# A change to a kernel

A Trainium2 kernel in Tile. Each change is traced through the code before it is run; then its result is given, and at the end why.

## The inputs

From the reference program:

~~~python
D_MODEL = 1024
BATCH = 1
SEQ = 256
DEPTH = 1
NSA_HEADS = 8
NSA_GROUPS = 2
NSA_HPG = NSA_HEADS // NSA_GROUPS
HEAD_DIM = 64
NSA_DIM = NSA_HEADS * HEAD_DIM
NSA_KV_DIM = NSA_GROUPS * HEAD_DIM
CMP_BLOCK = 32
CMP_STRIDE = 16
CMP_HIDDEN = 256
SEL_BLOCK = 64
SEL_TOPN = 16
WINDOW = 512
Q_BLOCK = 128
SEL_Q_BLOCK = 32
FORCE_BONUS = 1.0e4
ATTN_SCALE = HEAD_DIM ** -0.5
RWKV_HEADS = 8
RWKV_HEAD_DIM = 64
RWKV_DIM = RWKV_HEADS * RWKV_HEAD_DIM
LORA_W = 64
LORA_A = 64
LORA_G = 128
RWKV_GN_EPS = 64e-5
N_BUCKETS = 32
MAX_DISTANCE = 128
PEER_HEADS = 8
N_KEYS = 128
N_EXPERTS = N_KEYS * N_KEYS
PEER_KEY_DIM = 128
PEER_HALF = PEER_KEY_DIM // 2
PEER_TOPK = 16
PEER_TOKEN_BLOCK = 128
ALPHA = (2.0 * DEPTH) ** 0.25
BETA = (8.0 * DEPTH) ** -0.25
LN_EPS = 1e-5
NEG = -1e30
RWKV_COLS = 3 * RWKV_DIM + LORA_W + LORA_A + LORA_G
IN_SIZES = (NSA_DIM,) + (NSA_KV_DIM,) * 6 + (3 * NSA_HEADS, RWKV_COLS, 2 * D_MODEL)
D_IN = int(sum(IN_SIZES))
~~~

The reference program's inputs, by name, type and shape:

~~~text
x: float32 [1, 256, 1024]
ln_in_g: float32 [1024]
ln_in_b: float32 [1024]
rel_bias: float32 [32, 8]
w_in: float32 [1, 1024, 5144]
token_mu: float32 [1, 1792]
cmp_pos: float32 [1, 2, 32, 64]
cmp_w1: float32 [1, 2, 2048, 256]
cmp_b1: float32 [1, 2, 256]
cmp_w2: float32 [1, 2, 256, 64]
cmp_b2: float32 [1, 2, 64]
rwkv_w0: float32 [1, 512]
rwkv_w2: float32 [1, 64, 512]
rwkv_a0: float32 [1, 512]
rwkv_a2: float32 [1, 64, 512]
rwkv_g2: float32 [1, 128, 512]
rwkv_k_k: float32 [1, 512]
rwkv_k_a: float32 [1, 512]
rwkv_r_k: float32 [1, 8, 64]
rwkv_lnx_g: float32 [1, 512]
rwkv_lnx_b: float32 [1, 512]
w_o_nsa: float32 [1, 512, 1024]
w_o_rwkv: float32 [1, 512, 1024]
w_out: float32 [1, 1024, 1024]
ln_mix_g: float32 [1, 1024]
ln_mix_b: float32 [1, 1024]
peer_w_query: float32 [1, 1024, 1024]
peer_sub_keys: float32 [1, 8, 2, 128, 64]
peer_u: float32 [1, 16384, 1024]
peer_v: float32 [1, 16384, 1024]
ln_ffn_g: float32 [1, 1024]
ln_ffn_b: float32 [1, 1024]
~~~

## The kernel

This version passes the check below. Parts that the changes do not touch are left out, as marked.

~~~python
import math
from contextlib import ExitStack
import numpy as np
import concourse.bass as bass
import concourse.tile as tile
from concourse import mybir
from concourse._compat import with_exitstack
F32 = mybir.dt.float32
F32R = mybir.dt.float32r
BF16 = mybir.dt.bfloat16
I32 = mybir.dt.int32
U8 = mybir.dt.uint8
U32 = mybir.dt.uint32
AF = mybir.ActivationFunctionType
OP = mybir.AluOpType
AX = mybir.AxisListType
S, D, P = 256, 1024, 128
NT = S // P
KD = D // P
NP = 4
D_IN = 5144
ALPHA = 2.0 ** 0.25
LN_EPS = 1e-5
GN_EPS = 64e-5
NEG = -1e30
DEC = -math.exp(-0.5)
GC0 = 0.044715
GC1 = math.sqrt(2.0 / math.pi)
LEVELS = 7
NG, NT2 = 7, 4
AHEAD = 2
SIDE0, SIDE1 = 5.95, 1.8
N1 = 100
US = 76
HC, AHEADC = 5, 4
LAG = 5
RET1 = [124, 133, 141, 152, 162, 167, 181]
VB, VH, VL, SPENT = 4, 2, 2, 1
# ... lines 39 to 42 left out
C_LO, C_G, C_K, C_R, C_V, C_KC, C_VC, C_Q, C_KS, C_KW, C_MG = 0, 1, 2, 6, 10, 14, 15, 16, 20, 21, 22
N_CH = 38
PRM = ["w0", "a0", "k_k", "k_a", "lnx_g", "lnx_b", "r_k"]
CA = [("ident", 128), ("prm", 44), ("lnT", 32), ("iota", 128)]
CBK = [("bones", 128), ("cen", 128), ("lora", 512), ("g2", 512)]
CBF = [("lvl", LEVELS * 128), ("scan1", NP * 129)]
CC0 = [("flip", 128), ("pos", 32), ("cw2", 256), ("rbd", 32), ("sum4", 32)]
CCK = [("cm31", 1), ("gsel", 8), ("CB", 256)]
CD = [("sk", 1024)]
PACKS = [("ca", CA), ("cb", CBK), ("cbf", CBF), ("cc0", CC0), ("cc", CCK), ("cd", CD)]
def _tables():
# ... lines 54 to 69 left out
    c["sum4"] = np.tile(np.eye(32, dtype=np.float32), (4, 1))
    c["iota"] = np.tile(np.arange(P, dtype=np.float32), (P, 1))
    return c
def _buckets(d):
    d = np.maximum(d, 0)
    large = 16 + (np.log(np.maximum(d, 1).astype(np.float32) / np.float32(16))
                  / np.float32(math.log(128 / 16)) * np.float32(16)).astype(np.int32)
    return np.where(d < 16, d, np.minimum(large, 31))
def layout(inp):
# ... lines 79 to 132 left out
    s_, t_ = np.arange(P)[:, None], np.arange(P)[None, :]
# ... lines 134 to 139 left out
    o["neg1"] = np.tile(np.where(d >= 0, 0.0, NEG).astype(np.float32), (8, 1))
# ... lines 141 to 152 left out
def body(ctx: ExitStack, tc: tile.TileContext, I: dict, out: bass.AP, dbg=None, mark=lambda n: None):
    nc = tc.nc
    V, A, G, T, SY = nc.vector, nc.scalar, nc.gpsimd, nc.tensor, nc.sync
    def pool(stack, name, side):
        return stack.enter_context(tc.tile_pool(name=name, bufs=1, side=side, reuse_waits="tile"))
# ... lines 158 to 161 left out
    ps = ctx.enter_context(tc.tile_pool(name="psum", bufs=1, space=bass.MemoryType.PSUM))
    dr = ctx.enter_context(tc.tile_pool(name="dram", bufs=1, space=bass.MemoryType.DRAM))
    PSB = {"A": 2, "B": 3, "C": 2, "D": 1}
    def psum(shape, name, tag="C"):
        return ps.tile(shape, F32, name=name, tag=tag, bufs=PSB[tag])
    def gblk(shape, name, dt=F32):
        return bk.tile(shape, dt, name=name, tag="g", bufs=NG)
    def tmp(shape, name, bufs=2, dt=F32):
        return sb.tile(shape, dt, name=name, tag="t_" + name, bufs=bufs)
    def ktmp(shape, name, bufs=2):
        return kp.tile(shape, F32, name=name, tag="t_" + name, bufs=bufs)
    def bcast(ap, shape):
        return ap.to_broadcast(shape)
    def t2(shape, name, dt=F32):
        return sb.tile(shape, dt, name=name, tag="t2", bufs=NT2)
    def rt(shape, name):
        return sb.tile(shape, F32, name=name, tag="r_" + name)
    xs = []
    for ti in range(NT):
        x = sb.tile([P, D], F32, name="x", tag="t4", bufs=2)
        (SY, A)[ti].dma_start(x, I["x"][ti * P:(ti + 1) * P, :])
        xs.append(x)
    cs = {}
    def load_pack(name):
        items = dict(PACKS)[name]
        w = sum(n for _, n in items) + (256 if name == "cbf" else 0)
        if name == "cc0":
            t = sb.tile([P, w], F32, name=name, tag="t4", bufs=2)
        else:
            t = gblk([P, w], name) if name == "cbf" else {"ca": kp, "cd": bk}.get(name, cp).tile([P, w], F32, name=name)
        SY.dma_start(t, I[name])
        if name == "cbf":
            r = t
            t = cp.tile([P, w - 256], BF16, name="masks")
            A.activation(t, r[:, 0:w - 256], AF.Copy)
            amask = cp.tile([P, 256], U8, name="amask")
# ... lines 198 to 211 left out
    pr = {n: prm[:, 14 + 4 * i:18 + 4 * i] for i, n in enumerate(PRM)}
    b2k = prm[:, 42:43]
    lnT = cs["lnT"].rearrange("p (a k) -> p a k", a=4)
    def ln_params(i):
        t = gblk([P, 2, D], "lnp")
        SY.dma_start(t, bass.AP(tensor=I["ln"].tensor, offset=I["ln"].offset + 2 * i * D,
                                ap=[[0, P], [D, 2], [1, D]]))
        return t
    res, last = {}, {}
    def ln_stats(xin, mv):
        st = ktmp([P, 2, 6], "lnst")
        xv = xin.rearrange("p (c f) -> p c f", c=2)
        for c in range(2):
            V.bn_stats(st[:, c, :], xv[:, c, :])
        V.bn_aggr(mv, st)
    def layer_norm(xin, o):
        mv = ktmp([P, 2], "lnmv")
        ln_stats(xin, mv)
        rs = ktmp([P, 1], "lnrs")
        V.tensor_scalar(rs, mv[:, 1:2], LN_EPS, None, op0=OP.add)
        last["sqrt"] = A.activation(rs, rs, AF.Sqrt)
        V.reciprocal(rs, rs)
        V.tensor_scalar(o, xin, mv[:, 0:1], rs, op0=OP.subtract, op1=OP.mult)
    def copy(i, o, s):
        A.activation(o, s, AF.Copy)
    def transpose_to(dst, src, n, name, tag="C"):
        for k0 in range(0, n, 4):
            m = min(4, n - k0)
            p = psum([P, 4, P], name, tag)
            for k in range(m):
                T.transpose(p[:, k, :], src(k0 + k), ident)
            copy(k0 // 4, dst[:, k0:k0 + m, :], p[:, :m, :])
    def ln_transpose(xn, dst, li):
        for k0 in range(0, KD, 4):
            p = psum([P, 4, P], "pt")
            for k in range(4):
                T.transpose(p[:, k, :], xn[:, (k0 + k) * P:(k0 + k + 1) * P], ident)
            for k in range(4):
                g_, b_ = lnT[:, li, k0 + k:k0 + k + 1], lnT[:, li + 1, k0 + k:k0 + k + 1]
                if k0:
                    V.tensor_scalar(dst[:, k0 + k, :], p[:, k, :], g_, b_, op0=OP.mult, op1=OP.add)
                else:
                    A.activation(dst[:, k0 + k, :], p[:, k, :], AF.Identity, scale=g_, bias=b_)
    mark('ln_in')
    def split(hl, w, eng, hi=None):
        if hi is V:
            V.tensor_copy(hl[0], w)
        else:
            last["hi"] = A.activation(hl[0], w, AF.Copy)
        last["lo", eng] = ins = eng.tensor_tensor(hl[1], w, hl[0].bitcast(F32), op=OP.subtract)
        return ins
    def split_chunk(w, eng, hi_eng=None):
        hl = gblk([P, 2, KD, P], "hl", F32R)
        split((hl[:, 0], hl[:, 1]), w, eng, hi_eng)
        return hl[:, 0], hl[:, 1]
    hs = []
    hd_ = dr.tile([NT, P, D], F32, name="hd")
    for ti in range(NT):
# ... lines 270 to 275 left out
        h = kp.tile([P, D], F32, name=f"h{ti}", tag=f"h{ti}")
# ... lines 277 to 281 left out
    h32 = [sb.tile([P, KD, P], F32, name="h32", tag="t4", bufs=2) for _ in range(NT)]
    for n, (k0, ti) in enumerate(((0, 0), (0, 1), (4, 0), (4, 1))):
# ... lines 284 to 296 left out
    def section(n):
        cur[0] = n
        mark(n)
    def tick():
        for n, g in list(streams):
            mark(n)
            if next(g, streams) is streams:
                streams.remove((n, g))
        mark(cur[0])
    def proj_chunk(p, hi, lo):
        for k in range(KD):
            T.matmul(p, hi[:, k, :], hTh[:, k, :], start=k == 0, stop=False)
            T.matmul(p, hi[:, k, :], hTl[:, k, :], start=False, stop=False)
            T.matmul(p, lo[:, k, :], hTh[:, k, :], start=False, stop=k == KD - 1)
    def proj_pair(j, eng):
        if j < 2:
            wa = wa_pre[j]
        else:
            wa = gblk([P, 2, KD, P], "wa")
            SY.dma_start(wa, I["wa"][j])
        p = psum([P, 2, S], "pp", "A")
        for c in range(2):
            proj_chunk(p[:, c, :], *(split_chunk(wa[:, c], eng[c]) if j else hl_pre[c]))
            tick()
        return p
    section('proj_rw')
    LOG = sb.tile([P, 2, S], F32, name="LOG", tag="LOG")
    KRV = [[sb.tile([P, 4, P], F32, name=f"{n}{ti}", tag=f"{n}{ti}") for n in ("KT", "RT", "VT")]
           for ti in range(NT)]
    for j in range(7):
# ... lines 327 to 332 left out
        z = sb.tile([P, 2, S + 1], F32, name="z", tag=f"r_Tm{j % 2}")
        V.memset(z[:, :, 0:1], 0.0)
        A.activation(z[:, :, 1:], p, AF.Copy)
        d = sb.tile([P, 2, S], F32, name="zd", tag=f"r_Mm{j % 2}")
# ... lines 337 to 348 left out
    ASB = [cp.tile([P, 4, 2, 2, P], F32, name=f"ASB{g}") for g in range(2)]
    for g in range(2):
        G.memset(ASB[g].rearrange("p a b c d -> p (a b c d)"), 0.0)
    AR = cp.tile([P, 4, 2, P], F32, name="AR")
    hp0 = cp.tile([P, 14], F32, name="hp0")
# ... lines 354 to 358 left out
    def c4(ap, n=P):
        return bcast(ap[:, :, None], [P, 4, n])
    def by_channel(ti, o, i, name):
        if ti:
            for c in range(4):
                A.activation(o[:, c, :], i[:, c, :], AF.Copy, scale=pr[name][:, c:c + 1])
        else:
            V.tensor_mul(o, i, c4(pr[name]))
    def square(ti, o, i):
        if ti:
            A.activation(o, i, AF.Square)
        else:
            V.tensor_mul(o, i, i)
    def head_sums(src):
        p = psum([P, 8], "hs", "B")
        for c in range(4):
            T.matmul(p[:, 2 * c:2 * c + 2], src[:, c, :], bones[:, 0:P:64], start=True, stop=True)
        return p
    def head_spread(ti, r8, w):
        w4 = w.rearrange("p c (h d) -> p c h d", h=2)
        r4 = bcast(r8.rearrange("p (c h) -> p c h", h=2)[:, :, :, None], [P, 4, 2, 64])
        if ti:
            A.activation(w4, r4, AF.Copy)
        else:
            V.tensor_copy(w4, r4)
        p = psum([P, 4, P], "hb", "B")
        for c in range(4):
            T.transpose(p[:, c, :], w[:, c, :], ident)
        return p
    def rwkv(ti, st_prev):
# ... lines 389 to 413 left out
        L = rt([P, 4, 129], "L")
# ... lines 415 to 434 left out
        sq = sb.tile([P, 4, P], F32, name="sq", tag="r_Usb")
# ... lines 436 to 448 left out
        V.scalar_tensor_tensor(k2, k2, 1.0, K, op0=OP.add, op1=OP.mult)
# ... lines 450 to 452 left out
        BK = sb.tile([P, 2, 4, P], F32, name="BK", tag="bk")
# ... lines 454 to 469 left out
        Vn = sb.tile([P, 4, P], F32, name="Vn", tag="r_aa")
# ... lines 471 to 479 left out
        heads = [[(2 * g + i // 2, i % 2) for i in range(4)] for g in range(2)]
# ... lines 481 to 492 left out
        def lvl(l):
            return bcast(cs["lvl"][:, None, l * P:(l + 1) * P], [P, 4, P])
# ... lines 495 to 531 left out
        W = [sb.tile([P, 4, 64], F32, name=f"W{g}", tag=f"r_Z{g}") for g in range(2)]
# ... lines 533 to 561 left out
        if ti == 0:
            BKn = [sb.tile([P, 4, P], F32, name=f"BKn{q}", tag=f"r_Tm{q}") for q in range(2)]
# ... lines 564 to 570 left out
            st = cp.tile([P, 4, P], F32, name="state")
# ... lines 572 to 604 left out
    def rwkv0():
        for r in rwkv(0, None):
            res["rw"] = r
            yield
# ... lines 609 to 617 left out
    rb = cp.tile([32, 8], F32, name="rb")
# ... lines 619 to 621 left out
    oh2 = sb.tile([P, NT, 4, P], F32, name="oh2", tag="t4", bufs=2)
    SY.dma_start(oh2, I["oh2"])
    CB = cs["CB"].rearrange("p (t h n) -> p t h n", t=NT, h=8)
    rbd, pos = cs["rbd"], cs["pos"].rearrange("p (a b) -> p a b", a=2)
    cw2 = cs["cw2"].rearrange("p (a b c) -> p a b c", a=2, b=2)
    cb2 = cp.tile([P, 64], F32, name="cb2")
    SY.dma_start(cb2, bass.AP(tensor=I["cb2"].tensor, offset=I["cb2"].offset, ap=[[0, P], [1, 64]]))
    pb = psum([8, 512], "pb")
    T.matmul(pb, rb, oh1, start=True, stop=True)
    ext = t2([8, 512], "ext")
    V.tensor_add(ext, pb, neg1)
    extd = dr.tile([8, 512], F32, name="extd")
    G.dma_start(extd, ext)
    BH = cp.tile([P, 8, 256], F32, name="BH")
# ... lines 636 to 642 left out
    for ti in range(NT):
        pc = psum([P, 16, 8], "pcb")
# ... lines 645 to 648 left out
    def plain_pair(j, name, short=False):
        p = proj_pair(j, (G, G))
        t = t2([P, 2, S], name) if short else sb.tile([P, 2, S], F32, name=name, tag=name)
        copy(j, t, p)
        return t
    section('proj_nsa')
    CC = plain_pair(C_KC // 2, "CC", True)
    section('cmp')
    p4 = psum([P, 512], "pc1", "D")
    def cmp_in(kv):
        X = t2([P, 16, 2, 16], "X")
# ... lines 660 to 684 left out
    QT = []
# ... lines 686 to 691 left out
    for ti in range(NT):
# ... lines 693 to 695 left out
    KK = sb.tile([P, 2, 2, S], F32, name="KK", tag="KK")
# ... lines 697 to 705 left out
    VN = sb.tile([P, NT, 256], F32, name="VN", tag="VN")
    for ti in range(NT):
# ... lines 708 to 720 left out
    GTt = sb.tile([24, S], F32, name="GTt", tag="GTt")
    copy(0, GTt, p[0:24, :])
    load_pack("cd")
    sk = cs["sk"].rearrange("p (a b) -> p a b", a=8)
# ... lines 725 to 735 left out
    V.tensor_scalar(u2, u2, GC0, 1.0, op0=OP.mult, op1=OP.add)
    V.tensor_mul(u2, u2, u)
    A.activation(u2, u2, AF.Tanh, scale=GC1)
    V.scalar_tensor_tensor(u, u2, 1.0, u, op0=OP.add, op1=OP.mult)
# ... lines 740 to 742 left out
    HT = t2([P, 4, 32], "HT")
# ... lines 744 to 749 left out
    kcT = cp.tile([P, 2, 16], F32, name="kcT")
# ... lines 751 to 754 left out
    HV = t2([P, 2, 4, 32], "HV")
# ... lines 756 to 760 left out
    V.scalar_tensor_tensor(vt, pv, 0.5, cb2, op0=OP.mult, op1=OP.add)
    VC = cp.tile([P, 4, 2, 64], F32, name="VC")
# ... lines 763 to 766 left out
    ident8 = cp.tile([P, P], F32, name="ident8")
    A.activation(ident8, ident, AF.Copy, scale=8.0)
# ... lines 769 to 775 left out
        V.tensor_scalar(gt, gt, 0.5, 0.5, op0=OP.mult, op1=OP.add)
# ... lines 777 to 785 left out
        V.tensor_reduce(cmx, lc, axis=AX.X, op=OP.max)
        V.tensor_sub(lc, lc, bcast(cmx[:, :, None], [P, 8, 16]))
        A.activation(lc, lc, AF.Exp)
        V.tensor_reduce(cmx, lc, axis=AX.X, op=OP.add)
# ... lines 790 to 850 left out
    TG = [[(sb if ti else kp).tile([P, 8, P], F32, name=f"TG{ti}{q}", tag=f"TG1{q}" if ti else f"h{q}") for q in range(2)]
          for ti in range(NT)]
    def gates():
        section('gates')
        for j in range(8):
            p = proj_pair(C_MG // 2 + j, (G, V))
            for ti in range(NT):
                A.activation(TG[ti][j // 4][:, 2 * (j % 4):2 * (j % 4) + 2, :], p[:, :, ti * P:(ti + 1) * P], AF.Tanh, scale=0.5)
    def merge(ti, y):
        def load(name, n):
            r = []
            for q in range(2):
                t = gblk([P, 2, D], name)
                SY.dma_start(t, I[name][:, 4 * n + 2 * q:4 * n + 2 * q + 2, :])
                r.append(t)
            return r
        wo = load("wo", 0)
        yield
        mT = sb.tile([P, 8, P], F32, name="mT", tag="t4", bufs=2)
        for side in range(2):
            ys = y(side)
            nxt = load("wout" if side else "wo", 1 - side)
            for jg in range(2):
                p = psum([P, 4, P], "pm")
                for j in range(4):
                    for c in range(4):
                        T.matmul(p[:, j, :], wo[c // 2][:, c % 2, (4 * jg + j) * P:(4 * jg + j + 1) * P],
                                 ys[:, c, :], start=c == 0, stop=c == 3)
                j4 = slice(4 * jg, 4 * jg + 4)
                m = t2([P, 4, P], "m2") if side else mT[:, j4, :]
                V.scalar_tensor_tensor(m, TG[ti][side][:, j4, :], 1.0, p, op0=OP.add, op1=OP.mult)
# ... lines 882 to 885 left out
        h = kp.tile([P, D], F32, name=f"h{ti}", tag=f"h{ti}")
        SY.dma_start(h, hd_[ti])
        A.activation(h, h, AF.Copy, scale=ALPHA)
        for n in range(2):
            if n == 0:
                nxt = load("wout", 1)
            p = psum([P, 512], "pm")
            for k in range(KD):
                last["wout"] = T.matmul(p, mT[:, k, :], wo[k // 4].rearrange("p a d -> p (a d)")[:, k % 4 * 512:k % 4 * 512 + 512],
                                        start=k == 0, stop=k == KD - 1)
            V.scalar_tensor_tensor(h[:, n * 512:(n + 1) * 512], p, 0.5, h[:, n * 512:(n + 1) * 512],
                                   op0=OP.mult, op1=OP.add)
# ... lines 898 to 901 left out
        yield h, lp
    def merged(ti, h, lp, xT):
        ln_transpose(h, xT, 2)
        for n, op in enumerate((OP.mult, OP.add)):
            (V if ti else G).tensor_tensor(h, h, lp[:, n, :], op=op)
        return h
    def tables(ti, p):
        f = {n: p.tile([P, 8, 16], U32 if n == "ID" else F32, name=f"{n}{ti}") for n in ("GATE", "ID", "I1", "I2", "H")}
        f["ti"] = ti
        return f
    wq = {}
    def load_queries(q):
        wq[q] = gblk([P, 2, KD, P], "wq")
        SY.dma_start(wq[q], I["wq"][:, 2 * q:2 * q + 2, :, :])
    def scores(p, xT, hd):
        pq = psum([P, P], "pr")
        for k in range(KD):
            T.matmul(pq, wq[hd // 2][:, hd % 2, k, :], xT[:, k, :], start=k == 0, stop=k == KD - 1)
        qs = p.tile([P, P], F32, name="qs", tag="qs", bufs=1)
        A.activation(qs, pq, AF.Copy)
        sc = p.tile([P, 2, P], F32, name="sc", tag="sc", bufs=2 if p is sb else 4)
        if hd % 2 == 0 and hd < 6:
            load_queries(hd // 2 + 1)
        for p_ in range(2):
            pc = psum([P, P], "pr")
            r = slice(64 * p_, 64 * p_ + 64)
            last["scores"] = T.matmul(pc, qs[r, :], sk[r, hd, :], start=True, stop=True)
            A.activation(sc[:, p_, :], pc, AF.Copy)
        return sc
    def top_experts(p, f, sc, hd):
        def rtmp(shape, name, bufs=2, dt=F32):
            return p.tile(shape, dt, name=name, tag="t_" + name, bufs=bufs)
        halves = hd == 0 and f["ti"] == 0
        tv = rtmp([P, 2, 16], "tv")
        tix = rtmp([P, 2, 16], "tix", 2, U32)
        top = rtmp([P, 16], "top")
        pos = rtmp([P, 2, 16], "posn", 2, U32)
        pf = rtmp([P, 2, 16], "pf")
        cf = rtmp([P, 136], "cand", 1)
        tf = rtmp([P, 2, 17], "tf")
        iota = cs["iota"][:, None, 0:17]
        def lookup(r, first, width, q):
            n = r.stop - r.start
            e = rtmp([P, 16, 17], "eq", 2 if p is sb else 1)[:, r, 0:width]
            V.tensor_tensor(e, bcast(pf[:, q, r, None], [P, n, width]), bcast(iota[:, :, 0:width], [P, n, width]),
                            op=OP.is_equal)
            V.tensor_mul(e, e, bcast(tf[:, q, None, first:first + width], [P, n, width]))
            V.tensor_reduce(f["I" + "12"[q]][:, hd, r], e, axis=AX.X, op=OP.add)
        def split_position(r):
            V.tensor_scalar(pos[:, 1, r], pos[:, 0, r], 7, None, op0=OP.bitwise_and)
            V.tensor_scalar(pos[:, 0, r], pos[:, 0, r], 3, None, op0=OP.logical_shift_right)
            V.tensor_copy(pf[:, :, r], pos[:, :, r])
        def index(r):
            return V.scalar_tensor_tensor(f["ID"][:, hd, r], f["I1"][:, hd, r], 128.0, f["I2"][:, hd, r],
                                          op0=OP.mult, op1=OP.add)
        s8, s16 = slice(0, 8), slice(8, 16)
        for q in range(2):
            V.max(tv[:, q, s8], sc[:, q, :])
            V.max_index(tix[:, q, s8], tv[:, q, s8], sc[:, q, :])
        if halves:
            c64 = cf[:, 0:64]
            c8 = c64.rearrange("p (a b) -> p a b", b=8)
            V.tensor_add(c8, bcast(tv[:, 0, s8, None], [P, 8, 8]), bcast(tv[:, 1, None, s8], [P, 8, 8]))
            V.tensor_copy(tf[:, :, 0:8], tix[:, :, s8])
            V.max(top[:, s8], c64)
            V.max_index(pos[:, 0, s8], top[:, s8], c64)
            split_position(s8)
            for q in range(2):
                lookup(s8, 0, 8, q)
            last["ret"] = index(s8)
        with tc.issue_after(last["ret"].ins) if halves else ExitStack():
            for q in range(2):
                V.match_replace(sc[:, q, :], tv[:, q, s8], sc[:, q, :], -3e38)
                V.max(tv[:, q, s16], sc[:, q, :])
                V.max_index(tix[:, q, s16], tv[:, q, s16], sc[:, q, :])
            V.tensor_scalar(cf[:, 0:16], tv[:, 1, :], tv[:, 0, 0:1], None, op0=OP.add)
            V.tensor_add(cf[:, 16:136].rearrange("p (a b) -> p a b", b=8), bcast(tv[:, 0, 1:16, None], [P, 15, 8]),
                         bcast(tv[:, 1, None, s8], [P, 15, 8]))
            V.tensor_copy(tf[:, 0, 1:17], tix[:, 0, :])
            V.tensor_copy(tf[:, 0, 0:1], tix[:, 0, 0:1])
            V.tensor_copy(tf[:, 1, 0:16], tix[:, 1, :])
            if not halves:
                V.max(top[:, s8], cf)
                V.max_index(pos[:, 0, s8], top[:, s8], cf)
            V.match_replace(cf, top[:, s8], cf, -3e38)
            V.max(top[:, s16], cf)
            V.max_index(pos[:, 0, s16], top[:, s16], cf)
            r = s16 if halves else slice(0, 16)
            split_position(r)
            m = rtmp([P, 16], "m8")
            V.tensor_scalar(m[:, r], pf[:, 0, r], 1.0, 8.0, op0=OP.is_equal, op1=OP.mult)
            V.tensor_add(pf[:, 1, r], pf[:, 1, r], m[:, r])
            lookup(r, 0, 17, 0)
            lookup(r, 0, 16, 1)
            ins = index(r)
            if halves:
                last["ret"] = ins
        nm = rtmp([P, 3], "nm")
        V.tensor_scalar(nm[:, 0:1], top[:, 0:1], -1.0, None, op0=OP.mult)
        A.activation(top, top, AF.Exp, bias=nm[:, 0:1], accum_out=nm[:, 1:2])
        V.reciprocal(nm[:, 2:3], nm[:, 1:2])
        V.tensor_scalar(f["GATE"][:, hd, :], top, nm[:, 2:3], 0.5, op0=OP.mult, op1=OP.mult)
    def gather(dst, table, f, hd, k):
        G.indirect_dma_start(out=dst, out_offset=None, in_=I[table],
                             in_offset=bass.IndirectOffsetOnAxis(ap=f["ID"][:, hd, k:k + 1], axis=0))
    def dot(f, hd, k, u, x2, eng, xT=None):
        o = f["H"][:, hd, k:k + 1]
        if eng is T:
            for q in range(2):
                p = psum([P, 4, P], "pu", "A")
                with tc.issue_after(last["scores"].ins) if f["ti"] or "pin" in last else ExitStack():
                    for j in range(4):
                        T.transpose(p[:, j, :], u[:, (4 * q + j) * P:(4 * q + j + 1) * P], ident)
                A.activation(u[:, 512 * q:512 * q + 512].rearrange("p (a b) -> p a b", a=4), p, AF.Copy)
            p = psum([P, P], "pu", "A")
            for j in range(KD):
                T.matmul(p, u[:, j * P:(j + 1) * P], xT[:, j, :], start=j == 0, stop=j == KD - 1)
            V.tensor_tensor_reduce(out=u[:, 0:P], in0=p, in1=ident, scale=1.0, scalar=0.0, op0=OP.mult,
                                   op1=OP.add, accum_out=o)
        elif eng is V:
            last["dot"] = V.tensor_tensor_reduce(out=u, in0=u, in1=x2, scale=1.0, scalar=0.0, op0=OP.mult,
                                                 op1=OP.add, accum_out=o)
        else:
            G.tensor_tensor(u, u, x2, op=OP.mult)
            A.activation(u, u, AF.Copy, accum_out=o)
    eng = {"V": V, "A": A, "G": G, "T": T}
    def u_slots(f, x2, xT, slots, pattern):
        us = {}
        for n in range(len(slots) + LAG):
            if n < len(slots):
                if n % 2 == 0:
                    u = gblk([P, 2, D], "u")
                us[n] = u[:, n % 2, :]
                gather(us[n], "u", f, *slots[n])
            m = n - LAG
            if m >= 0:
                dot(f, *slots[m], us.pop(m), x2, eng[pattern[m % len(pattern)]], xT)
            yield
    def gelu_gate(p, h, gate, n):
        a, c = (p.tile([P, 128], F32, name=m, tag="ge_" + m)[:, 0:n] for m in "ac")
        A.activation(a, h, AF.Square, scale=math.sqrt(GC0))
        V.scalar_tensor_tensor(a, a, 1.0, h, op0=OP.add, op1=OP.mult)
        A.activation(a, a, AF.Tanh, scale=GC1)
        V.tensor_mul(c, h, gate)
        V.scalar_tensor_tensor(c, a, 1.0, c, op0=OP.add, op1=OP.mult)
        return c
    def slot_major(p, f, n):
        fl = lambda t: t.rearrange("p a b -> p (a b)")[:, 0:n]
        val = gelu_gate(p, fl(f["H"]), fl(f["GATE"]), n)
        pt = psum([P, 3, P], "pr")
        for i, t in enumerate((fl(f["I1"]), fl(f["I2"]), val)):
            T.transpose(pt[0:n, i, :], t, ident)
        st = (lp_ if f["ti"] else p).tile([P, 3, P], F32, name=f"st{f['ti']}")
        if n < P:
            G.memset(st, 0.0)
        A.activation(st[0:n], pt[0:n], AF.Copy)
        return st
    def weights(p, tags, st, W, engs):
        neg = p.tile([P, P], F32, name="neg")
        A.activation(neg, st[:, 1], AF.Copy, scale=-1.0)
        for t0 in range(0, P, 4):
            tag, bufs = tags[t0 // 4 % len(tags)]
            ab = p.tile([P, 2, 4, P], F32, name="ab", tag=tag, bufs=bufs)
# ... lines 1065 to 1067 left out
                V.tensor_scalar(a4[:, q], cs["iota"], st[:, 0, t:t + 1], st[:, 2, t:t + 1],
                                op0=OP.is_equal, op1=OP.mult)
            e = engs[t0 // 4 % len(engs)]
            if e is V:
                V.tensor_tensor(b4, bcast(cs["iota"][:, None, :], [P, 4, P]),
                                bcast(st[:, 1, t0:t0 + 4, None], [P, 4, P]), op=OP.is_equal)
            for q in range(4):
                if e is G:
                    G.tensor_scalar(b4[:, q], cs["iota"], st[:, 1, t0 + q:t0 + q + 1], None, op0=OP.is_equal)
# ... lines 1077 to 1081 left out
            for q in range(4):
                T.matmul(pw[:, q], b4[:, q], a4[:, q], start=True, stop=True)
            A.activation(W[:, :, t0:t0 + 4], pw.rearrange("p t i -> p i t"), AF.Copy)
            yield
    def nsa_(ti):
        for r in nsa(ti):
            res[f"yn{ti}"] = r
            yield
    def mix1():
        a, b = rwkv(1, res["rw"][1]), nsa_(1)
        for n, _ in enumerate(range(100)):
            mark('rwkv1')
            r = next(a, None)
            if r is None:
                break
            res["rw"] = r
            mark('nsa1')
            if n % 3 == 0:
                next(b, None)
            yield
        for _ in b:
            yield
        mark('merge1')
        for r in merge(1, lambda side: res["rw"][0] if side else res["yn1"]):
            res[1] = r
            yield
            mark('merge1')
# ... lines 1109 to 1111 left out
    m0 = merge(0, lambda side: res["rw"][0] if side else res["yn0"])
    next(m0)
    while any(n == "nsa0" for n, _ in streams):
        tick()
    mark('merge0')
    next(m0)
    while streams:
        tick()
    mark('merge0')
    for r in m0:
        h0, lp0 = r or (None, None)
    xT0 = bk.tile([P, 8, P], F32, name="x2T0")
    xa = merged(0, h0, lp0, xT0)
    if dbg and dbg.ti == 0:
        dbg("x2", xa)
        if dbg.stop == "mix":
            return
    mark("ret0")
    f0 = tables(0, bk)
    load_queries(0)
    xd = dr.tile([P, D], F32, name="xd")
    SY.dma_start(xd, xa)
    def retrieve0(hd):
        mark("ret0")
        with tc.issue_after(last["ret"].ins) if hd else ExitStack():
            top_experts(sb, f0, scores(sb, xT0, hd), hd)
    retrieve0(0)
    def retrieve1(h):
        mark("ret1")
        sc1[h] = scores(lp_, xT1, h)
        if h < HC:
            top_experts(lp_, f1, sc1[h], h)
    side = mix1()
    after = (last["wout"], last["sqrt"])
    mark("exp0")
    for n, _ in enumerate(u_slots(f0, xa, xT0, [(hd, k) for hd in range(8) for k in range(16)], POOL0)):
        if n % 16 == AHEAD and n < 112:
            retrieve0(n // 16 + 1)
        if n >= SIDE0 and (n - SIDE0) % SIDE1 < 1 and side:
            with ExitStack() as st:
                for i in after:
                    st.enter_context(tc.issue_after(i.ins))
                st.enter_context(tc.issue_after(last["dot"].ins))
                if next(side, 0) == 0:
                    side = None
            after = ()
        if n == N1:
            assert side is None
            h1, lp1 = res[1]
            mixing.close()
            lp_ = pool(ctx, "late", "left")
            rp = pool(retrieving, "ret", "right")
            W0 = lp_.tile([P, P, P], F32, name="W0")
            f1 = tables(1, lp_)
            xT1 = rp.tile([P, 8, P], F32, name="x2T1")
            mark("merge1")
            xb = merged(1, h1, lp1, xT1)
            mark("ret1")
            load_queries(0)
            sc1 = {0: scores(lp_, xT1, 0)}
            top_experts(lp_, f1, sc1[0], 0)
            last["pin"] = True
        if n in RET1:
            retrieve1(RET1.index(n) + 1)
        mark("exp0")
    ENG0, ENG1 = ([eng[c] for c in s] for s in (BENG0, BENG1))
    mark("W0")
    st0 = slot_major(rp, f0, 128)
    build = weights(rp, [("ab", 3)], st0, W0, ENG0)
    mark("exp1")
    slots = [(hd, k) for hd in range(8) for k in range(16)]
    ub, pend = slots[:US], slots[US:]
    for n, _ in enumerate(u_slots(f1, xb, xT1, ub, POOL1)):
        mark("ret1")
        if P + n in RET1:
            retrieve1(RET1.index(P + n) + 1)
        mark("W0")
        if n % 2:
            next(build, None)
        mark("exp1")
    for _ in build:
        pass
    mark("W1")
    st1 = slot_major(rp, f1, US)
    retrieving.close()
    loading.close()
    vp = pool(ctx, "v", "right")
    W1 = vp.tile([P, P, P], F32, name="W1")
    Y1 = kp.tile([P, D], F32, name="Y1", tag="h0")
    A.activation(Y1, xb, AF.Copy, scale=ALPHA)
    def uv_gather(hd, k):
        mark("exp1")
        u, v = (lp_.tile([P, D], F32, name=n, tag="uv", bufs=4) for n in "uv")
        gather(u, "u", f1, hd, k)
        gather(v, "v", f1, hd, k)
        return hd, k, u, v
    def uv_weight(hd, k, u, v):
        mark("exp1")
        dot(f1, hd, k, u, xb, V)
        h, gate = f1["H"][:, hd, k:k + 1], f1["GATE"][:, hd, k:k + 1]
        t = lp_.tile([P, 4], F32, name="ht", tag="ht", bufs=4)
        a, b, c = (t[:, i:i + 1] for i in range(3))
        A.activation(a, h, AF.Square, scale=math.sqrt(GC0))
        A.activation(a, a, AF.Identity, scale=h, bias=h)
        A.activation(b, a, AF.Tanh, scale=GC1)
        A.activation(c, h, AF.Copy, scale=gate)
        A.activation(b, b, AF.Identity, scale=c, bias=c)
        return v, b
    def uv_add(v, b):
        mark("exp1")
        V.scalar_tensor_tensor(Y1, v, b, Y1, op0=OP.mult, op1=OP.add)
    flow, late = [None, None, None], list(range(HC, 8))
    def uv_step(phase):
        if phase == 0:
            h = pend[min(AHEADC, len(pend) - 1)][0] if pend else 0
            if h in late:
                mark("ret1")
                late.remove(h)
                top_experts(lp_, f1, sc1[h], h)
            flow[0] = uv_gather(*pend.pop(0)) if pend else None
        elif phase == 1:
            flow[1], flow[2] = flow[2] and uv_weight(*flow[2]), flow[0]
        elif flow[1]:
            uv_add(*flow[1])
            flow[1] = None
    due = {}
    def plan(n):
        for phase in range(3):
            due.setdefault(n + phase, []).append(phase)
    for n, _ in enumerate(weights(vp, [("v", VB), ("vh", VH), ("vl", VL)], st1, W1, ENG1)):
        if (n + 1) % UV0 < 1:
            plan(n)
# ... lines 1244 to 1249 left out
    def spent(W, k):
        return W[:, 8 * k:8 * k + 8].rearrange("p a b -> p (a b)")
    def row_block(c):
        free = [spent(W, k) for k in range(SPENT) for W in (W0, W1)] if c >= 8 * SPENT + 2 else []
        n = (c - 8 * SPENT) % (VB + len(free))
        return free[n] if n < len(free) else vp.tile([P, D], F32, name="v", tag="v", bufs=VB)
    for c in range(P):
        v = row_block(c)
        SY.dma_start(v, I["v"][c * P:(c + 1) * P, :])
        vh, vl = (vp.tile([P, D], F32R, name="v" + n, tag="v" + n, bufs=b) for n, b in (("h", VH), ("l", VL)))
        slot = (c + 1) % UV1 < 1
        low = split((vh, vl), v, G if slot else V)
        high = last["hi"]
        if c % 2 == 0:
            wh, wl = (vp.tile([P, 2, 2, P], F32R, name="w" + n, tag="w" + n, bufs=2) for n in "hl")
            for ti, W in enumerate((W0, W1)):
                split((wh[:, ti], wl[:, ti]), W[:, c:c + 2], V)
        def product(ti, w_, v_, c=c, first=(wh, vh), final=vl):
            for n in range(2):
                T.matmul(acc[ti][n], w_[:, ti, c % 2], v_[:, n * 512:(n + 1) * 512],
                         start=c == 0 and w_ is first[0] and v_ is first[1], stop=c == P - 1 and v_ is final)
        if c < P - 2:
            for parts in (((wh, vh), (wl, vh)), ((wh, vl),)):
# ... lines 1273 to 1277 left out
        if slot:
            plan(base + c)
        with tc.issue_after(low.ins), tc.issue_after(high.ins), tc.issue_after(last["lo", V].ins):
            for phase in sorted(due.pop(base + c, []), reverse=True):
                uv_step(phase)
        mark("V")
    for ti in range(NT):
# ... lines 1285 to 1300 left out
    for ti, x in enumerate((xa, Y1)):
# ... lines 1302 to 1306 left out
        rs = lp_.tile([P, 2], F32, name="rs", tag="ht", bufs=4)
# ... lines 1308 to 1311 left out
    for ti, x in enumerate((xa, Y1)):
# ... lines 1313 to 1325 left out
def kernel(**inputs):
# ... lines 1327 to 1331 left out
    for n, a in arrs.items():
        aps[n] = nc.dram_tensor(f"in_{n}_dram", a.shape, mybir.dt.from_np(a.dtype), kind="ExternalInput").ap()
        feeds[f"in_{n}_dram"] = np.ascontiguousarray(a)
    o = nc.dram_tensor("out_0_dram", (S, D), F32, kind="ExternalOutput").ap()
# ... lines 1336 to 1340 left out
~~~

## The check

Each version is built for the chip and then run in the instruction-level simulator with its race detector on. The run must end, and the outputs must be finite and agree with the reference within bounds. A version can fail by a data race, a semaphore race, a deadlock, NaN or inf, wrong values, a read of memory that it has not written, or a refusal by the build. The simulator fills memory that was never written with NaN and refuses most reads of bytes that still belong to an earlier tile. Tile gives a tile its slot at its first write; tiles of one tag take their slots in the order in which the code first writes them, while other ready work may be reordered; a deadlock over slots is found when the kernel is built.

## Change 1, to the kernel above

~~~diff
--- before.py
+++ after.py
@@ -32,9 +32,10 @@
 SIDE0, SIDE1 = 5.95, 1.8
 N1 = 100
 US = 76
-HC, AHEADC = 5, 4
+GROUPS = [[(0,), (1,), (2, 3), (4, 5), (6, 7)], [(0, 1), (2, 3), (4, 5), (6, 7)]]
+NOW1, AHEADC = 3, 4
 LAG = 5
-RET1 = [124, 133, 141, 152, 162, 167, 181]
+RET1 = [128, 146, 164]
 VB, VH, VL, SPENT = 4, 2, 2, 1
 BENG0, BENG1 = 'A', 'AGAGV'
 UV0, UV1 = 8, 2.6
@@ -913,94 +914,97 @@
     def load_queries(q):
         wq[q] = gblk([P, 2, KD, P], "wq")
         SY.dma_start(wq[q], I["wq"][:, 2 * q:2 * q + 2, :, :])
-    def scores(p, xT, hd):
-        pq = psum([P, P], "pr")
-        for k in range(KD):
-            T.matmul(pq, wq[hd // 2][:, hd % 2, k, :], xT[:, k, :], start=k == 0, stop=k == KD - 1)
-        qs = p.tile([P, P], F32, name="qs", tag="qs", bufs=1)
+    def scores(p, xT, heads):
+        n, h0 = len(heads), heads[0]
+        pq = psum([P, n, P], "pr")
+        for i, hd in enumerate(heads):
+            for k in range(KD):
+                T.matmul(pq[:, i], wq[hd // 2][:, hd % 2, k, :], xT[:, k, :], start=k == 0, stop=k == KD - 1)
+        qs = p.tile([P, 2, P], F32, name="qs", tag="t_eq" if p is sb else "qs", bufs=1)[:, 0:n]
         A.activation(qs, pq, AF.Copy)
-        sc = p.tile([P, 2, P], F32, name="sc", tag="sc", bufs=2 if p is sb else 4)
-        if hd % 2 == 0 and hd < 6:
-            load_queries(hd // 2 + 1)
-        for p_ in range(2):
-            pc = psum([P, P], "pr")
-            r = slice(64 * p_, 64 * p_ + 64)
-            last["scores"] = T.matmul(pc, qs[r, :], sk[r, hd, :], start=True, stop=True)
-            A.activation(sc[:, p_, :], pc, AF.Copy)
+        if (h0 + n) % 2 == 0 and h0 + n < 8:
+            load_queries((h0 + n) // 2)
+        sc = p.tile([P, 4, P], F32, name="sc", tag="sc", bufs=1 if p is sb else 2)[:, 0:2 * n]
+        pc = psum([P, 2 * n, P], "pr")
+        for i, hd in enumerate(heads):
+            for q in range(2):
+                r = slice(64 * q, 64 * q + 64)
+                last["scores"] = T.matmul(pc[:, 2 * i + q], qs[r, i, :], sk[r, hd, :], start=True, stop=True)
+        A.activation(sc, pc, AF.Copy)
         return sc
-    def top_experts(p, f, sc, hd):
-        def rtmp(shape, name, bufs=2, dt=F32):
-            return p.tile(shape, dt, name=name, tag="t_" + name, bufs=bufs)
-        halves = hd == 0 and f["ti"] == 0
-        tv = rtmp([P, 2, 16], "tv")
-        tix = rtmp([P, 2, 16], "tix", 2, U32)
-        top = rtmp([P, 16], "top")
-        pos = rtmp([P, 2, 16], "posn", 2, U32)
-        pf = rtmp([P, 2, 16], "pf")
-        cf = rtmp([P, 136], "cand", 1)
-        tf = rtmp([P, 2, 17], "tf")
-        iota = cs["iota"][:, None, 0:17]
-        def lookup(r, first, width, q):
-            n = r.stop - r.start
-            e = rtmp([P, 16, 17], "eq", 2 if p is sb else 1)[:, r, 0:width]
-            V.tensor_tensor(e, bcast(pf[:, q, r, None], [P, n, width]), bcast(iota[:, :, 0:width], [P, n, width]),
-                            op=OP.is_equal)
-            V.tensor_mul(e, e, bcast(tf[:, q, None, first:first + width], [P, n, width]))
-            V.tensor_reduce(f["I" + "12"[q]][:, hd, r], e, axis=AX.X, op=OP.add)
+    def top_experts(p, f, sc, heads):
+        n, h0 = len(heads), heads[0]
+        hs_ = slice(h0, h0 + n)
+        def rtmp(shape, name, dt=F32):
+            return p.tile([P, 2] + shape, dt, name=name, tag="t_" + name, bufs=1)[:, 0:n]
+        halves = h0 == 0 and f["ti"] == 0
+        tv, tix = rtmp([2, 16], "tv"), rtmp([2, 16], "tix", U32)
+        top, pos = rtmp([16], "top"), rtmp([2, 16], "posn", U32)
+        pf, tf = rtmp([2, 16], "pf"), rtmp([2, 16], "tf")
+        cf = rtmp([136], "cand")
+        def lookup(r, width, q):
+            m = r.stop - r.start
+            e = rtmp([16, 16], "eq")[:, :, r, 0:width]
+            V.tensor_tensor(e, bcast(pf[:, :, q, r, None], [P, n, m, width]),
+                            bcast(cs["iota"][:, None, None, 0:width], [P, n, m, width]), op=OP.is_equal)
+            V.tensor_mul(e, e, bcast(tf[:, :, q, None, 0:width], [P, n, m, width]))
+            V.tensor_reduce(f["I" + "12"[q]][:, hs_, r], e, axis=AX.X, op=OP.add)
         def split_position(r):
-            V.tensor_scalar(pos[:, 1, r], pos[:, 0, r], 7, None, op0=OP.bitwise_and)
-            V.tensor_scalar(pos[:, 0, r], pos[:, 0, r], 3, None, op0=OP.logical_shift_right)
-            V.tensor_copy(pf[:, :, r], pos[:, :, r])
+            V.tensor_scalar(pos[:, :, 1, r], pos[:, :, 0, r], 7, None, op0=OP.bitwise_and)
+            V.tensor_scalar(pos[:, :, 0, r], pos[:, :, 0, r], 3, None, op0=OP.logical_shift_right)
+            V.tensor_copy(pf[:, :, :, r], pos[:, :, :, r])
         def index(r):
-            return V.scalar_tensor_tensor(f["ID"][:, hd, r], f["I1"][:, hd, r], 128.0, f["I2"][:, hd, r],
+            return V.scalar_tensor_tensor(f["ID"][:, hs_, r], f["I1"][:, hs_, r], 128.0, f["I2"][:, hs_, r],
                                           op0=OP.mult, op1=OP.add)
         s8, s16 = slice(0, 8), slice(8, 16)
-        for q in range(2):
-            V.max(tv[:, q, s8], sc[:, q, :])
-            V.max_index(tix[:, q, s8], tv[:, q, s8], sc[:, q, :])
+        each = [(i, q) for i in range(n) for q in range(2)]
+        for i, q in each:
+            V.max(tv[:, i, q, s8], sc[:, 2 * i + q, :])
+            V.max_index(tix[:, i, q, s8], tv[:, i, q, s8], sc[:, 2 * i + q, :])
         if halves:
-            c64 = cf[:, 0:64]
+            c64 = cf[:, 0, 0:64]
             c8 = c64.rearrange("p (a b) -> p a b", b=8)
-            V.tensor_add(c8, bcast(tv[:, 0, s8, None], [P, 8, 8]), bcast(tv[:, 1, None, s8], [P, 8, 8]))
-            V.tensor_copy(tf[:, :, 0:8], tix[:, :, s8])
-            V.max(top[:, s8], c64)
-            V.max_index(pos[:, 0, s8], top[:, s8], c64)
+            V.tensor_add(c8, bcast(tv[:, 0, 0, s8, None], [P, 8, 8]), bcast(tv[:, 0, 1, None, s8], [P, 8, 8]))
+            V.tensor_copy(tf[:, :, :, s8], tix[:, :, :, s8])
+            V.max(top[:, 0, s8], c64)
+            V.max_index(pos[:, 0, 0, s8], top[:, 0, s8], c64)
             split_position(s8)
             for q in range(2):
-                lookup(s8, 0, 8, q)
+                lookup(s8, 8, q)
             last["ret"] = index(s8)
         with tc.issue_after(last["ret"].ins) if halves else ExitStack():
-            for q in range(2):
-                V.match_replace(sc[:, q, :], tv[:, q, s8], sc[:, q, :], -3e38)
-                V.max(tv[:, q, s16], sc[:, q, :])
-                V.max_index(tix[:, q, s16], tv[:, q, s16], sc[:, q, :])
-            V.tensor_scalar(cf[:, 0:16], tv[:, 1, :], tv[:, 0, 0:1], None, op0=OP.add)
-            V.tensor_add(cf[:, 16:136].rearrange("p (a b) -> p a b", b=8), bcast(tv[:, 0, 1:16, None], [P, 15, 8]),
-                         bcast(tv[:, 1, None, s8], [P, 15, 8]))
-            V.tensor_copy(tf[:, 0, 1:17], tix[:, 0, :])
-            V.tensor_copy(tf[:, 0, 0:1], tix[:, 0, 0:1])
-            V.tensor_copy(tf[:, 1, 0:16], tix[:, 1, :])
-            if not halves:
-                V.max(top[:, s8], cf)
-                V.max_index(pos[:, 0, s8], top[:, s8], cf)
-            V.match_replace(cf, top[:, s8], cf, -3e38)
-            V.max(top[:, s16], cf)
-            V.max_index(pos[:, 0, s16], top[:, s16], cf)
+            for i, q in each:
+                s = sc[:, 2 * i + q, :]
+                V.match_replace(s, tv[:, i, q, s8], s, -3e38)
+                V.max(tv[:, i, q, s16], s)
+                V.max_index(tix[:, i, q, s16], tv[:, i, q, s16], s)
+            V.tensor_add(cf[:, :, 0:16], tv[:, :, 1, :], bcast(tv[:, :, 0, 0:1], [P, n, 16]))
+            V.tensor_add(cf[:, :, 16:136].rearrange("p h (a b) -> p h a b", b=8),
+                         bcast(tv[:, :, 0, 1:16, None], [P, n, 15, 8]), bcast(tv[:, :, 1, None, s8], [P, n, 15, 8]))
+            V.tensor_copy(tf, tix)
+            for i in range(n):
+                c, t, at = cf[:, i], top[:, i], pos[:, i, 0]
+                if not halves:
+                    V.max(t[:, s8], c)
+                    V.max_index(at[:, s8], t[:, s8], c)
+                V.match_replace(c, t[:, s8], c, -3e38)
+                V.max(t[:, s16], c)
+                V.max_index(at[:, s16], t[:, s16], c)
             r = s16 if halves else slice(0, 16)
             split_position(r)
-            m = rtmp([P, 16], "m8")
-            V.tensor_scalar(m[:, r], pf[:, 0, r], 1.0, 8.0, op0=OP.is_equal, op1=OP.mult)
-            V.tensor_add(pf[:, 1, r], pf[:, 1, r], m[:, r])
-            lookup(r, 0, 17, 0)
-            lookup(r, 0, 16, 1)
-            ins = index(r)
-            if halves:
-                last["ret"] = ins
-        nm = rtmp([P, 3], "nm")
-        V.tensor_scalar(nm[:, 0:1], top[:, 0:1], -1.0, None, op0=OP.mult)
-        A.activation(top, top, AF.Exp, bias=nm[:, 0:1], accum_out=nm[:, 1:2])
-        V.reciprocal(nm[:, 2:3], nm[:, 1:2])
-        V.tensor_scalar(f["GATE"][:, hd, :], top, nm[:, 2:3], 0.5, op0=OP.mult, op1=OP.mult)
+            m = rtmp([16], "m8")[:, :, r]
+            V.tensor_scalar(m, pf[:, :, 0, r], 1.0, 8.0, op0=OP.is_equal, op1=OP.mult)
+            V.tensor_add(pf[:, :, 1, r], pf[:, :, 1, r], m)
+            V.tensor_scalar(pf[:, :, 0, r], pf[:, :, 0, r], -1.0, 0.0, op0=OP.add, op1=OP.max)
+            for q in range(2):
+                lookup(r, 16, q)
+            last["ret"] = index(r)
+        nm = rtmp([3], "nm")
+        V.tensor_scalar(nm[:, :, 0:1], top[:, :, 0:1], -1.0, None, op0=OP.mult)
+        for i in range(n):
+            A.activation(top[:, i], top[:, i], AF.Exp, bias=nm[:, i, 0:1], accum_out=nm[:, i, 1:2])
+        V.reciprocal(nm[:, :, 2:3], nm[:, :, 1:2])
+        V.scalar_tensor_tensor(f["GATE"][:, hs_, :], top, 0.5, bcast(nm[:, :, 2:3], [P, n, 16]), op0=OP.mult, op1=OP.mult)
     def gather(dst, table, f, hd, k):
         G.indirect_dma_start(out=dst, out_offset=None, in_=I[table],
                              in_offset=bass.IndirectOffsetOnAxis(ap=f["ID"][:, hd, k:k + 1], axis=0))
@@ -1131,22 +1135,23 @@
     load_queries(0)
     xd = dr.tile([P, D], F32, name="xd")
     SY.dma_start(xd, xa)
-    def retrieve0(hd):
+    def retrieve0(g):
         mark("ret0")
-        with tc.issue_after(last["ret"].ins) if hd else ExitStack():
-            top_experts(sb, f0, scores(sb, xT0, hd), hd)
+        with tc.issue_after(last["ret"].ins) if g else ExitStack():
+            top_experts(sb, f0, scores(sb, xT0, GROUPS[0][g]), GROUPS[0][g])
     retrieve0(0)
-    def retrieve1(h):
+    def retrieve1(g):
         mark("ret1")
-        sc1[h] = scores(lp_, xT1, h)
-        if h < HC:
-            top_experts(lp_, f1, sc1[h], h)
+        sc1[g] = scores(lp_, xT1, GROUPS[1][g])
+        if g < NOW1:
+            top_experts(lp_, f1, sc1[g], GROUPS[1][g])
     side = mix1()
+    RET0 = [16 * (g[0] - 1) + AHEAD for g in GROUPS[0][1:]]
     after = (last["wout"], last["sqrt"])
     mark("exp0")
     for n, _ in enumerate(u_slots(f0, xa, xT0, [(hd, k) for hd in range(8) for k in range(16)], POOL0)):
-        if n % 16 == AHEAD and n < 112:
-            retrieve0(n // 16 + 1)
+        if n in RET0:
+            retrieve0(RET0.index(n) + 1)
         if n >= SIDE0 and (n - SIDE0) % SIDE1 < 1 and side:
             with ExitStack() as st:
                 for i in after:
@@ -1168,8 +1173,8 @@
             xb = merged(1, h1, lp1, xT1)
             mark("ret1")
             load_queries(0)
-            sc1 = {0: scores(lp_, xT1, 0)}
-            top_experts(lp_, f1, sc1[0], 0)
+            sc1 = {}
+            retrieve1(0)
             last["pin"] = True
         if n in RET1:
             retrieve1(RET1.index(n) + 1)
@@ -1220,14 +1225,15 @@
     def uv_add(v, b):
         mark("exp1")
         V.scalar_tensor_tensor(Y1, v, b, Y1, op0=OP.mult, op1=OP.add)
-    flow, late = [None, None, None], list(range(HC, 8))
+    flow, late = [None, None, None], list(range(NOW1, len(GROUPS[1])))
     def uv_step(phase):
         if phase == 0:
             h = pend[min(AHEADC, len(pend) - 1)][0] if pend else 0
-            if h in late:
+            g = next(i for i, heads in enumerate(GROUPS[1]) if h in heads)
+            if g in late:
                 mark("ret1")
-                late.remove(h)
-                top_experts(lp_, f1, sc1[h], h)
+                late.remove(g)
+                top_experts(lp_, f1, sc1[g], GROUPS[1][g])
             flow[0] = uv_gather(*pend.pop(0)) if pend else None
         elif phase == 1:
             flow[1], flow[2] = flow[2] and uv_weight(*flow[2]), flow[0]
~~~

### Trace

1. Hunks in order.
- Constants: `HC` is replaced by `GROUPS` and `NOW1 = 3`; `RET1` becomes [128, 146, 164].
- `scores`: takes one or two heads. `pq` is PSUM [P, n, P], tag C. `qs` is [P, 2, P], tag `t_eq` in `sb`. `load_queries` fires on `(h0 + n) % 2 == 0`. `sc` is [P, 4, P] with bufs 1 or 2. One PSUM tile `pc` [P, 2n, P] now takes all score matmuls and is evacuated by one copy.
- `top_experts`: every temporary gains a head axis, bufs=1. `tf` is 16 wide. A clamp on `pf` replaces the 17th column. `last["ret"]` is always set. `GATE` is written by `scalar_tensor_tensor`.
- `retrieve0`, `retrieve1`, `RET0`: driven by groups.
- The `N1` block calls `retrieve1(0)`.
- `uv_step`: `late` holds groups.

2. Does `pq` accumulate correctly? For n = 2 it is 2 × 128 × 4 = 1024 B per partition, one bank. Head 0 runs k = 0..7 to its `stop`, then head 1's `start=k == 0` clears the written-bits of the bank. The Trainium skill, "PSUM — Partial Sum Buffer", states that this clears bits and not data. Matmuls complete in program order, so head 0's sum is finished and survives until `A.activation(qs, pq, AF.Copy)`.

3. `pc` in size: [P, 4, P] fp32 is 2048 B, exactly one bank; for n = 1 it is 1024 B, also within one bank. Each matmul has `start=True, stop=True` and disjoint columns, so no accumulation is lost.

4. Do the writers of `pc` come from the same row tile? The line is `T.matmul(pc[:, 2 * i + q], qs[r, i, :], sk[r, hd, :], ...)` with `r = slice(64 * q, 64 * q + 64)`. For q = 0 both operands start at partition 0 with K = 64; for q = 1 they start at partition 64. The Trainium skill, "TensorE: Matmul & The Clock Gate", states that the row of the tile position follows the operands' start partition, and that matmuls in distinct row groups run concurrently, a few nanoseconds apart at the start. So q = 0 and q = 1 are two row tiles. Both outputs span all 128 PSUM partitions, hence all four quadrants.

First trip, `retrieve0(0)`, heads (0,): matmul A from rows 0–63 writes bytes 0–511 of the bank, matmul B from rows 64–127 writes bytes 512–1023 of the same bank. For heads (2, 3) the order is rows 0, 64, 0, 64 into columns 0, 128, 256, 384 of one bank: three row-tile switches.

5. What separates A from B? Before the change `pc = psum([P, P], "pr")` stood inside `for p_ in range(2)`. Each half had its own tile; with `"C": 2` the two live tiles lay in different banks, and any reuse of a slot waited for the `A.activation` that read it. The change hoists `pc` out of the loop and removes the per-half copy, and that separation goes with it. A and B are neighbours on TensorE, both ready once `qs` is written. Tile gives two TensorE instructions queue order only, which does not suffice across row tiles in one bank. Start and end in program order do not prevent overlap. The PSUM page of the Trainium skill states that different row tiles must not access one bank at the same time, that software has to synchronise them, and that such writes with 4 or more fp32 columns raised the collision error. Here each has 128 columns. No printed line places a wait between A and B. This is a PSUM bank conflict, on the first call of `scores`.

6. Does `qs` under tag `t_eq` deadlock or alias? `qs` is 1024 B; `eq` is 2 × 16 × 16 × 4 = 2048 B; both carry bufs=1. Order of first writes: `qs`, then `e` in each `lookup`, then the next `qs`. `qs` is released after the score matmuls, which need nothing from `lookup`. Each `e` is released by its `tensor_reduce`. The chain is linear, without a cycle. In `lp_` the tag is `qs`, separate.

7. Are the queries loaded before use? Tile 0: `load_queries(0)` precedes. Group (0,): h0 + n = 1, no load. Group (1,): 2, loads `wq[1]`. (2, 3): 4, loads `wq[2]`. (4, 5): 6, loads `wq[3]`. (6, 7): 8, none. Tile 1: (0, 1) loads 1, (2, 3) loads 2, (4, 5) loads 3. Every `wq[hd // 2]` exists at its read. The `wq` tiles are held longer in tag `g` with `NG = 7`: `wq[2]` from n = 18 to n = 50, `wq[3]` from 50 to 82. `LAG = 5` keeps about three or four `u` blocks live. The other users in `merge` are partly left out, so the slot count cannot be completed.

8. Are the indices ready for the gathers? `RET0` = 16·(1−1)+2, 16·1+2, 16·3+2, 16·5+2 = [2, 18, 50, 82]. Heads 1, 2, 4, 6 are first gathered at n = 16, 32, 64, 96, each later. The last retrieval at 82 precedes `mixing.close()` at n = 100. The first loop runs n = 0..132, so 128 fires group 1 there. In the second loop P + n starts at 128 again: at n = 0, `P + n in RET1` holds, and `retrieve1(1)` runs a second time. The old list had 124 only in the first loop and 133 only in the second. The repeat recomputes `sc1[1]` from `wq[1]`, still referenced, reloads `wq[2]`, and rewrites the same `ID` and `GATE` values for heads 2 and 3 before their gather at n = 32. The values are equal. `wq[1]` now stays live until the repeat, and the first `wq[2]` has no reader. Group 2 fires at n = 18, before head 4 at n = 64; group 3 scores at n = 36.

9. `late` = [3]. `pend` starts at slot 76; `slot_major(rp, f1, US)` needs heads 0–4, written by groups 0–2. Group 3's `top_experts` runs when `pend[4]` reaches head 6, four slots ahead of its gather. `sc1[3]` holds one of two `sc` slots, and no later `sc` is requested.

10. Is the clamp equal to the old table? A position p in `cf` gives a = p >> 3 in 0..16. Old: `tf[0][0] = tix[0]`, `tf[0][a] = tix[a-1]`. New: `m` is computed from a == 1 first, then `max(a - 1, 0)` indexes `tf = tix`. a = 0 and 1 give 0, a = 16 gives 15: the same entries. In the `halves` branch `lookup(s8, 8, q)` reads `tf[..., 0:8]`, written by the copy just above. All reads use `[:, 0:n]`, so the unwritten second head is untouched. The widest operand is [P, n, 16, 16], three free dimensions.

11. Space: `sb` gains about 2 KiB in some tags and loses `qs`; `lp_` gains under 3 KiB. The pool totals depend on omitted lines and cannot be formed.

12. Weighing. The arithmetic, the load order and the tags `t_eq` and `sc` close. Slot pressure on `g` and space remain possible build refusals but are not shown. The fault of step 5 follows from printed lines and occurs at the first `scores` call: two row tiles write one PSUM bank with nothing between them. The forecast is a data race by PSUM bank conflict.

Verdict before the run: it fails with a data race (chance of passing: 10 in 100).

### Result

The version failed with a data race.

~~~text
PsumBankConflict: PSUM bank conflict (core 0): PE WRITE(pr_2430) and the earlier PE WRITE(pr_2430) both use PSUM bank 4, partitions 0-31, and nothing orders them: the earlier instruction is PE instruction #1449 and engine PE is only synchronized with PE instructions through #1447. PSUM collision: two Tensor Engine matmuls from different row tiles (stationary operands at SBUF partitions 0 and 64, tiling mode 64x128) write the same PSUM bank quadrant (partitions 0-127 and 0-127) without ordering. The PE array runs different row tiles of one tiling mode concurrently; on trn2 this is NRT error 1004 (PSUM_COLLISION) at 4 or more fp32 columns per matmul and silently wrong sums at 1-2 columns.
Prior Instruction I-2431 :  PE Matmult wait:S[Activation_49]>=175 out=[dt.float32@pr_2430_set:[[256, 128], [1, 128]]] in=[dt.float32@cd_1332_set:[[1024, 64], [1, 128]], dt.float32@qs_2427_set:[[256, 64], [1, 128]]] start_tensor_calc=True stop_tensor_calc=True tile_size=(64, 128) tile_position=(0, 0) 
Current Instruction I-2432 :  PE Matmult out=[dt.float32@pr_2430_set+128:[[256, 128], [1, 128]]] in=[dt.float32@cd_1332_set+65536:[[1024, 64], [1, 128]], dt.float32@qs_2427_set+16384:[[256, 64], [1, 128]]] start_tensor_calc=True stop_tensor_calc=True tile_size=(64, 128) tile_position=(64, 0)  update:S[PE_49]+=2
~~~

## Trying a fix

Step 5 found this fault. I-2431 (row 0) and I-2432 (row 64) are the q = 0 and q = 1 score matmuls; both write pr_2430, the hoisted `pc`, in bank 4. PE #1449 is synchronized only through #1447. A live PSUM tile of its own for each of these two row tiles would keep them apart.

~~~diff
--- before.py
+++ after.py
@@ -926,10 +926,10 @@
             load_queries((h0 + n) // 2)
         sc = p.tile([P, 4, P], F32, name="sc", tag="sc", bufs=1 if p is sb else 2)[:, 0:2 * n]
-        pc = psum([P, 2 * n, P], "pr")
-        for i, hd in enumerate(heads):
-            for q in range(2):
-                r = slice(64 * q, 64 * q + 64)
-                last["scores"] = T.matmul(pc[:, 2 * i + q], qs[r, i, :], sk[r, hd, :], start=True, stop=True)
-        A.activation(sc, pc, AF.Copy)
+        for q in range(2):
+            pc = psum([P, n, P], "pr")
+            r = slice(64 * q, 64 * q + 64)
+            for i, hd in enumerate(heads):
+                last["scores"] = T.matmul(pc[:, i], qs[r, i, :], sk[r, hd, :], start=True, stop=True)
+            A.activation(sc[:, q:2 * n:2, :], pc, AF.Copy)
         return sc
     def top_experts(p, f, sc, heads):
~~~

Each `pc` now has matmuls of one row tile only. Two live tiles lie in different banks, and a slot is reused only after its copy. The stepped copy fills planes q and 2 + q of `sc`, as `top_experts` expects. Each call takes three tag C tiles instead of two, the count that the kernel before the change used. The repeated group at n = 128 and errors past the first call stay possible, but the grouped arithmetic checks out. Chance of passing: 85 in 100.

The patched version passed the check.

The run confirms that no row-tile conflict is left and that values and slots hold; the patched version was not run on a chip. The patch cures the fault and keeps the grouping, but gives up the single copy of the scores. The cause misreads the message in "PE #1449 is synchronized only through #1447": #1449 is the earlier instruction, and engine PE is synchronized through #1447. `RET1` still fires group 1 twice at 128.

## Why change 1 failed

The rule stands in the Trainium skill, "PSUM — Partial Sum Buffer": different row tiles must not write one bank at the same time, and software has to keep them apart. Before the change `pc = psum([P, P], "pr")` inside the loop over halves did so. A chip would be harmed too: that page reports error 1004 from 4 fp32 columns per matmul, and these have 128 (not run on a chip).

The trace in hindsight. Steps 4 and 5 decided it.

Step 11 is false in "`sb` gains about 2 KiB in some tags": before padding, `t_cand` grows by 544 B (544 to 1088), `sc` stays at 2048 B, `t_eq` falls from 2176 to 2048 B, `t_tf` from 272 to 256 B, and the 512 B of `qs` go, about 112 B less in all.

Step 7 is false in "The `wq` tiles are held longer in tag `g`". In tile 0 the old kernel loaded `wq[2]` at n = 18 and last read it for head 5 at n = 66, and it loaded `wq[3]` at 50 and last read it for head 7 at 98. The change ends these spans at 50 and 82, so they are shorter.

Steps 7 and 11 rested on left-out lines. The version was built and reached the simulator, which settles slot pressure on `g` and space. The double `retrieve1(1)` of step 8 remains in the patched version, since `RET1` is unchanged there, and the check passes with it.

To carry over. When several matmul outputs are merged into one PSUM tile to save a copy, compare the start partitions of their operands: matmuls from different row tiles of one tiling mode that would write the same PSUM bank quadrant need different banks, as separate live PSUM tiles give them, or a wait or an explicit drain between them, even with disjoint columns.
